# A change to a kernel

A Trainium2 kernel in raw Bass. Each change is traced through the code before it is run; then its result is given, and at the end why.

## The inputs

From the reference program:

~~~python
D_MODEL = 1024
BATCH = 1
SEQ = 256
DEPTH = 2
EXPAND = 2
D_INNER = EXPAND * D_MODEL
N_MEM = 256
EPS = 1e-6
NEG = -1e30
BIG = 1e30
POOL_WINDOWS = (2, 4, 8, 16)
POOL_WIDTH = 3 * D_INNER // 8
POOL_GROUP = POOL_WIDTH // len(POOL_WINDOWS)
RET_HEADS = 4
RET_DK = 128
RET_DV = 192
RET_CHUNK = 128
ROPE_BASE = 10000.0
MEM_HEADS = 4
MEM_DH = 128
MEM_WIDTH = MEM_HEADS * MEM_DH
NSA_HEADS = 12
NSA_KV = 2
NSA_HPG = NSA_HEADS // NSA_KV
NSA_DH = 128
CMP_BLOCK = 32
CMP_STRIDE = 16
CMP_HIDDEN = 256
SLC_BLOCK = 64
SLC_TOPK = 8
WINDOW = 512
NSA_QBLOCK = 32
REL_BUCKETS = 32
REL_MAX_DIST = 128
EVEN_SPLITS = (POOL_WIDTH, RET_HEADS * RET_DK, RET_HEADS * RET_DK, RET_HEADS * RET_DV, MEM_WIDTH, D_INNER)
ODD_SPLITS = (NSA_HEADS * NSA_DH,) + (NSA_KV * NSA_DH,) * 6 + (3 * NSA_HEADS, MEM_WIDTH, D_INNER)
EVEN_COLS = sum(EVEN_SPLITS)
ODD_COLS = sum(ODD_SPLITS)
GRID_W = 64
NA_HEADS = 8
NA_HEAD_DIM = 64
NA_WIN_ROWS = 8
NA_WIN_COLS = 16
MLA_HEADS = 8
MLA_Q_RANK = 384
def setup_inputs(seed=0):
    out = dict(first_inputs(seed))
    for name, value in second_inputs(seed + 1).items():
        if name != "x":
            out[name + "_2"] = value
    return out
def setup_inputs(seed=0):
    import zlib
    import numpy as np
    out = dict(_drawn_inputs(seed))
    spreads = {}
    factors = {'mem_norm_g': 8.0,
     'od_cmp_pe': 3.039,
     'od_cmp_b1': 8.0,
     'norm_mix_2': 7.392,
     'na_rpb_2': 6.171,
     'mla_q_norm_2': 8.0,
     'mla_kv_norm_2': 8.0,
     'norm_moe_2': 3.784,
     'norm_ple_2': 178.154,
     'norm_final_2': 181.211}
    for name, (base, spread) in spreads.items():
        noise = np.random.default_rng([zlib.crc32(name.encode()), seed]).standard_normal(out[name].shape)
        drawn = base * np.exp(spread * noise) if base else spread * noise
        out[name] = __import__('jax').numpy.asarray(drawn.astype(out[name].dtype))
    for name, factor in factors.items():
        out[name] = (out[name] * factor).astype(out[name].dtype)
    return out
~~~

## The kernel

This version passes the check below. Parts that the changes do not touch are left out, as marked.

~~~python
from contextlib import ExitStack
import numpy as np
import concourse.bass as bass
from concourse import mybir
ALU = mybir.AluOpType
ACT = mybir.ActivationFunctionType
F32 = mybir.dt.float32
AX = mybir.AxisListType.X
P = 128
T = 256
TT = T // P
D = 1024
KC = D // P
# ... lines 14 to 17 left out
RH, RDK, RDV = 4, 128, 192
HALFV = RDV // 2
MH = 4
NH, NKV, HPG = 12, 2, 6
CB, CS, NCMP = 32, 16, 15
BUCKETS = 32
WIN = (2, 4, 8, 16)
PAD = 16
# ... lines 26 to 28 left out
NAH, NAD = 8, 64
NADR, NADC = 15, 31
GRIDW = 64
MLH, MLN, MLR, MLV = 8, 64, 32, 64
QR, KVR = 384, 256
# ... lines 34 to 36 left out
GC_MEM, GC_EVEN, GC_ODD, GC_POOL, GC_B1, GC_L = 0, 8, 16, 24, 32, 36
GL = 29
GROWS = GC_L + LAYERS * GL
def const_arrays():
    i = np.arange(P)
    cols = [np.eye(P, dtype=np.float32)]
    at = {"ident": (0, P)}
    def put(name, a):
        a = np.asarray(a, np.float32).reshape(P, -1)
        at[name] = (sum(c.shape[1] for c in cols), a.shape[1])
# ... lines 47 to 57 left out
    first = np.arange(PAD)
# ... lines 59 to 77 left out
    hot = np.zeros((BUCKETS + 1, 512), np.float32)
    hot[bucket, np.arange(512)] = 1.0
# ... lines 80 to 85 left out
    def link(self, ins):
        self.n += 1
        ins.then_inc(self.sem, 1)
        self.eng.wait_ge(self.sem, self.base + self.n)
# ... lines 90 to 111 left out
def attention(heads, fill, s="S", t="T", v="V"):
    fill = list(fill)
    take = lambda: [fill.pop(0)] if fill else []
    out = [(s, 0)] + take()
    for h in range(heads):
        if h + 1 < heads:
            out += [(s, h + 1)]
        out += [(t, h)] + take() + [(v, h)]
    return out + fill
def proj(name, *idx):
# ... lines 122 to 135 stand in the diff
       + proj("o_q", 0) + [("cmpO", 0)]
       + [("NS", 0)] + proj("o_q", 1)
       + [e for h, f in enumerate([("o_gate", 0), ("o_q", 2), ("o_gate", 1), ("o_q", 3), ("o_gate", 2), ("o_q", 4),
                                   ("o_gate", 3), ("o_q", 5), ("o_gate", 4), ("o_gate", 5), None, None])
          for e in [("NT", h)] + ([("NS", h + 1)] if h + 1 < NH else [])
# ... lines 141 to 154 left out
def task_at(l, name, i):
# ... lines 156 to 158 left out
    k = LAYER_TASKS.index((name, i))
    b = k % PBANKS
# ... lines 161 to 173 stand in the diff
    if entry[0] == "proj":
        name, i = entry[1:]
        n = SHARE.get(name, 1)
# ... lines 177 to 188 left out
def slots_of(units, start=0):
    at = {}
    for u in units:
        at[u] = start
# ... lines 193 to 204 left out
def with_outs(plan):
    out = []
    for e in plan:
        if e[:2] == ("proj", "pool"):
            out += [("outu", 0, e[2]), e]
# ... lines 210 to 216 stand in the diff
                + [("outu", 1, i) for i in range(5, 8)] + [e]
            k = out.index(("proj", "o_gate", 5))
            out.insert(k + 1, ("outu", 1, 0))
            out.insert(out.index(("NT", NH - 2)) + 1, ("outu", 1, 1))
# ... lines 221 to 225 left out
def with_splits(plan, at):
# ... lines 227 to 233 left out
    for n, k in enumerate(tasks):
        unit = unit_of(plan[k])
        if unit[0] in SPLIT and unit not in HEADS + EARLY:
# ... lines 237 to 263 left out
def build(nc, a, out, at):
    ctx = ExitStack()
    with ctx:
# ... lines 267 to 275 left out
        banks = [ctx.enter_context(nc.psum_tensor(f"bank{i}", [P, 512], F32)) for i in range(8)]
# ... lines 277 to 284 left out
        def view(off, rows, *dims, start=0):
            n = int(np.prod(dims))
            v = big[start:start + rows, off:off + n]
            if len(dims) == 1:
                return v
            names = "abcd"[:len(dims)]
            return v.rearrange(f"p ({' '.join(names)}) -> p {' '.join(names)}",
                               **{c: d for c, d in zip(names, dims)})
# ... lines 293 to 295 left out
        u_at = take(TT * D)
        u = view(u_at, P, TT, D)
        uT_at = top[0]
        uT = view(take(KC * T), P, KC, T)
# ... lines 300 to 304 left out
        def con(name):
            o, n = at[name]
            return big[:, con_at + o:con_at + o + n]
        ident = con("ident")
        gT_at = take(GROWS)
        gT = view(gT_at, P, GROWS)
        gl = view(take(GL), P, GL)
        peT_at = take(64)
        th_at = take(1024)
# ... lines 314 to 319 left out
        G_at = take(20 * T)
        G = view(G_at, P, 20, T)
# ... lines 322 to 326 left out
        lastg = view(G_at, P, D)
        arena = top[0]
        rqT_at = take(2048)
        rqT, rkT = view(rqT_at, P, RH, T), view(rqT_at + 1024, P, RH, T)
# ... lines 331 to 344 stand in the diff
        gnr = view(gst + 32, P, 2, TT)
        rot = view(u_at, P, 2, TT, 4, 64)
        top[0] = arena
        qT_at = take(NH * T)
# ... lines 349 to 355 left out
        S_W = 528
# ... lines 357 to 369 left out
        yb = view(sx_at, P, TT, D)
# ... lines 371 to 379 left out
        Q = view(F_at, P, TT, MLH, MLN + MLR)
        ql, kvl = view(take(TT * QR), P, TT, QR), view(take(TT * KVR), P, TT, KVR)
# ... lines 382 to 406 left out
        pT = view(after_spare, P, TT, T)
# ... lines 408 to 415 stand in the diff
        rpb_out, biastile_out = sem("rpb_out"), sem("biastile_out")
# ... lines 417 to 423 left out
        rows_clear, setup_psum, setup_sb = sem("rows_clear"), sem("setup_psum"), sem("setup_sb")
# ... lines 425 to 436 left out
        qkT_psum, qkT_ready = sem("qkT_psum"), sem("qkT_ready")
        r_sc, r_att, r_o, r_var, r_rstd, r_on, r_tp, r_y = (
            sem("ret_" + n) for n in ("scores", "att", "o", "var", "rstd", "on", "oT_psum", "y"))
        pooled_ready = sem("pooled")
# ... lines 441 to 459 left out
        def done(eng, ins, s, n):
            ins.then_inc(s, 1)
            eng.wait_ge(s, n)
# ... lines 463 to 470 left out
        def wait_evicted(eng, l, name, i):
            _, b, n = task_at(l, name, i)
            eng.wait_ge(evict[b], n)
# ... lines 474 to 477 left out
        def slot_at(l, unit, second=False):
# ... lines 479 to 483 left out
        def split_at(l, unit):
            return SPLIT_FIRST.index(unit) if l is None else \
                len(SPLIT_FIRST) + SPLIT_LAYER.index(unit) + l * len(SPLIT_LAYER)
        def words_of(name, *i):
# ... lines 488 to 503 stand in the diff
                off = uT_at + (KC + c) * T
            return big_r[:, off:off + 2 * T].rearrange("p (k t) -> p k t", k=2)
# ... lines 506 to 514 left out
            return j if l is None else 3 + j + 3 * l
        def out_at(l, j):
# ... lines 517 to 523 stand in the diff
        @block.sync
        def _(sp):
# ... lines 526 to 529 left out
            e_off = dict(e_za=0, e_rq=768, e_rk=1280, e_rv=1792, e_xq=2560, e_gate=3072)
# ... lines 531 to 537 left out
            def load(src, rows, *dims, split=False):
                s, rnd, n = w.next()
                if n >= RING:
                    sp.wait_ge(begun, n - RING + 2 + (rnd - n // RING - 1) * RING)
                sp.dma_start(slot_view(s, rows, *dims), src).then_inc(units_in[s], 16)
                if split:
                    w.next()
            def tall(m, c0, n):
                load(m[:, c0:c0 + n].rearrange("(k p) c -> p k c", p=P), P, KC, n, split=name in SPLIT)
            def wide(m, r0, rows):
                load(m[r0:r0 + 2 * rows, :].rearrange("(k p) c -> p k c", p=rows), rows, 2, D, split=True)
            for unit in FIRST_UNITS:
                name, i = unit[0], unit[1]
# ... lines 551 to 560 stand in the diff
                    tall(a["od_w_in"][0], o_off[name], 3 * NH)
# ... lines 562 to 568 stand in the diff
                elif name == "cmp2":
                    load(a["od_cmp_w2"][0].rearrange("v (k p) c -> p (v k) c", p=P), P, 4, P)
# ... lines 571 to 581 left out
            def tall_l(m, l, n, c0, cols, r0=0, rows=None, split=False):
                rows = rows or n
                load(rows_of(m, l, n, r0, rows, c0, cols).rearrange("(k p) c -> p k c", p=P), P, rows // P, cols,
                     split=split)
            def deep(m, row, per):
                s, rnd, n = w.next()
                last = w.next()[2] if per == 4 else n
                sp.wait_ge(begun, last - RING + 2 + (rnd - n // RING - 1) * RING)
# ... lines 590 to 643 left out
        def _(pe):
            mm = nc.tensor.matmul
            w = Ring()
            class Unit:
# ... lines 648 to 668 left out
                def at(s, rows, *dims):
                    v = ring[0:rows, s.slot * SLOT:s.slot * SLOT + int(np.prod(dims))]
                    return v.rearrange("p (a b) -> p a b", a=dims[0])
# ... lines 672 to 679 left out
                def mark(s, ins):
                    if s.first:
                        if s.step:
                            ins.then_inc(begun, s.step)
                        s.first = False
                    return ins
            class Spare(Unit):
# ... lines 687 to 690 left out
                def at(s, rows, *dims):
                    return s.words
            unit = [None]
            def tr(dst, src):
                rows = src.shape[0]
                return nc.tensor.transpose(dst, src, ident[0:rows, 0:rows])
# ... lines 697 to 723 left out
            def product(dst, terms, start, stop):
                for n, (lhsT, rhs) in enumerate(terms):
                    ins = unit[0].mark(mm(dst, lhsT, rhs, start=start and n == 0, stop=stop and n == len(terms) - 1))
                return ins
            def feat(bank, n, src, k_n, chunks=2, wv=None):
                width = n // chunks
                for c in range(chunks):
                    cols = slice(c * width, (c + 1) * width)
                    for k in range(k_n):
                        if src is uT:
                            lo, hi = unit[0].parts(n)
                            wh, wl, xh, xl = hi[:, k, cols], lo[:, k, cols], uTh_r[:, k, :], uT_r[:, k, :]
                            if coming[0] is not None:
                                arrived(k)
                            terms = [(wh, xh), (wh, xl), (wl, xh)]
                        else:
                            terms = [((unit[0].at(P, k_n, n) if wv is None else wv)[:, k, cols], src[:, k, :])]
                        ins = product(bank[0:width, c * T:(c + 1) * T], terms, k == 0, k == k_n - 1)
                return ins
            def tok(bank, n, src, k_n):
                for t in range(TT):
                    toks = slice(t * P, (t + 1) * P)
                    for k in range(k_n):
# ... lines 747 to 751 left out
                            terms = [(xh, wh), (xl, wh), (xh, wl)]
                        else:
# ... lines 754 to 759 stand in the diff
                    unit[0] = Unit(l, (name, i) if name in SPLIT else None)
                if not isinstance(n, int) or n > 1:
# ... lines 762 to 764 left out
                bank, U = banks[b], unit[0]
                if name in ("e_mk", "o_mk"):
# ... lines 767 to 774 stand in the diff
                    ins = tok(bank, 3 * NH, uT, KC)
                elif name == "ql":
                    ins = tok(bank, 192, uT, KC)
# ... lines 778 to 786 stand in the diff
                        ins = U.mark(mm(bank[:, 0:384], lnq[:, kk, (i % 2) * P:(i % 2 + 1) * P], wv[:, kk, :],
                                        start=kk == 0, stop=kk == 2))
                elif name == "wkv":
                    wv = U.at(P, 2, 512)
                    if i % 3 < 2:
                        for hh in range(2):
                            c0 = (2 * (i % 3) + hh) * P
# ... lines 794 to 816 left out
            def scores(l, h, i, kind):
# ... lines 818 to 828 left out
                if kind == "ml" and h == 0:
                    pe.wait_ge(QT_ready, 4 * (l + 1))
                    pe.wait_ge(ln_ready, 4 * (l + 1))
                    for c in range(6):
                        wait_evicted(pe, l, "wkv", c)
# ... lines 834 to 1043 left out
            for j, plan in enumerate((EVEN, ODD_PE)):
                kind = "eo"[j]
                P_, _ = (e_P, e_pT) if j == 0 else (o_P, o_pT)
                for entry in plan:
# ... lines 1048 to 1060 left out
                    elif what == "bias":
                        pe.wait_ge(table_in, 32)
                        pe.wait_ge(setup_sb, 2)
                        mm(banks[3][0:NH, :], table, hot, start=True, stop=True).then_inc(setup_psum, 1)
# ... lines 1065 to 1070 left out
                    elif what == "qkT":
                        if h == 0:
# ... lines 1073 to 1075 left out
                            pe.wait_ge(pT_ready, MH)
# ... lines 1077 to 1083 left out
                        ins.then_inc(qkT_psum, 1)
                    elif what == "RS":
                        if h == 0:
                            pe.wait_ge(qkT_ready, 4)
                            pe.wait_ge(exp_done, 2 * MH)
                        if h >= 2:
                            pe.wait_ge(r_att, h - 1)
# ... lines 1091 to 1093 left out
                    elif what == "RO":
                        pe.wait_ge(r_att, h + 1)
                        if h == 0:
                            pe.wait_ge(pv_read, MH)
# ... lines 1098 to 1106 left out
                    elif what == "RT":
                        pe.wait_ge(r_on, h + 1)
                        if h < 2:
# ... lines 1110 to 1119 stand in the diff
                        pe.wait_ge(pT_ready, 2 * MH)
                        pe.wait_ge(pv_read, 2 * MH)
                        for kv in range(2):
                            pe.wait_ge(c_x, kv + 1)
                            for part in range(4):
                                U = Unit()
                                wv = U.at(P, KC, 256)
# ... lines 1127 to 1139 left out
                    elif what == "cmpO":
                        U = Unit()
                        wv = U.at(P, 4, P)
# ... lines 1143 to 1175 left out
            for l in range(LAYERS):
# ... lines 1177 to 1249 left out
                def batch(b):
# ... lines 1251 to 1260 left out
                    for q in range(BATCH):
                        m = l * NE + b * BATCH + q
                        for up in range(2):
                            for part in range(2):
# ... lines 1265 to 1267 left out
                                U = Spare(l, 2 * q + up) if spare else Unit(double=True)
                                wv = U.at(P, 4, D)
# ... lines 1270 to 1286 left out
                        for j in range(4):
                            U = Unit()
                            wv = U.at(P, 2, D)
# ... lines 1290 to 1308 left out
        def _(act):
            A = nc.scalar.activation
            act.dma_start(big[:, con_at:con_at + ncon], a["consts"]).then_inc(consts_in, 16)
            act.wait_ge(rows_clear, 2)
            def rows(name, r0, n, off, w=P):
                src = bass.AP(a[name].tensor, off, [[w, n], [1, w]])
# ... lines 1315 to 1321 stand in the diff
                for c, (name, n) in zip((0, 8, 16, 24, 27), (("norm_mix_2", 8), ("norm_moe_2", 8), ("norm_ple_2", 8),
                                                             ("mla_q_norm_2", 3), ("mla_kv_norm_2", 2))):
                    rows(name, r + c, n, l * n * P)
            act.dma_start(perow, a["od_cmp_pe"][0].rearrange("v l d -> (v l) d")).then_inc(rows_in, 16)
            act.dma_start(table[0:BUCKETS], a["rel_bias"]).then_inc(table_in, 16)
            act.dma_start(hot, a["hot"]).then_inc(table_in, 16)
            act.dma_start(decay.rearrange("p h t -> p (h t)"), a["decay"]).then_inc(decay_in, 16)
            def tile_ss(t, src, sums=ss):
                A(u[:, t, :], src, ACT.Square, accum_out=sums[:, t:t + 1]).then_inc(norm_ss[t], 1)
# ... lines 1331 to 1333 left out
            def split(l, *unit):
                s0, rnd, _ = slot_at(l, unit)
                s1, _, free = slot_at(l, unit, True)
# ... lines 1337 to 1339 left out
                n, r = words_of(*unit), rows_of_unit(unit)
                A(slot_words(s1, n, ring_r)[0:r], slot_words(s0, n)[0:r], ACT.Copy).then_inc(units_in[s1], 16)
# ... lines 1342 to 1355 stand in the diff
                        act.wait_ge(pv_read, MH + 2 * i + 2)
                    else:
# ... lines 1358 to 1360 left out
                A(g_high(j, c)[0:r], G[0:r, c:c + 2, :], ACT.Copy).then_inc(g_hi, 1)
# ... lines 1362 to 1377 left out
            def copy(dst, src, s):
                return A(dst, src, ACT.Copy).then_inc(s, 1)
            COPY = {
                "e_xq": lambda i, b: (e_xq[:, 2 * i:2 * i + 2, :], b), "e_mk": lambda i, b: (e_mk[:, 2 * i:2 * i + 2, :], b),
                "o_xq": lambda i, b: (o_xq[:, 2 * i:2 * i + 2, :], b), "o_mk": lambda i, b: (o_mk[:, 2 * i:2 * i + 2, :], b),
# ... lines 1383 to 1389 stand in the diff
                "o_q": lambda i, b: (qT[:, 2 * i:2 * i + 2, :], b),
                "naq": lambda i, b: (naq[:, 2 * i:2 * i + 2, :], b), "nak": lambda i, b: (nak[:, 2 * i:2 * i + 2, :], b),
                "nav": lambda i, b: (nav[:, :, 256 * i:256 * i + 256], b),
                "ql": lambda i, b: (ql[:, :, 192 * i:192 * i + 192], b[:, :, 0:192]),
# ... lines 1394 to 1396 left out
            TANH = {"o_gl": lambda i, b: (gts, b[:, :, 0:3 * NH]),
                    "ga": lambda i, b: (G[:, 2 * i:2 * i + 2, :], b),
                    "gb": lambda i, b: (G[:, 8 + 2 * i:10 + 2 * i, :], b)}
            def evacuate(l, name, i):
# ... lines 1401 to 1409 left out
                elif name in COPY:
                    wait_done(act, l, name, i)
                    if name == "e_za":
                        act.wait_ge(rows_clear, 3)
                        if i:
                            act.wait_ge(pooled_ready, i)
                    dst, src = COPY[name](i, b)
                    inc_evicted(A(dst, src, ACT.Copy), l, name, i)
                elif name in TANH:
                    wait_done(act, l, name, i)
                    dst, src = TANH[name](i, b)
                    inc_evicted(A(dst, src, ACT.Tanh, scale=0.5), l, name, i)
                elif name == "wq":
                    wait_done(act, l, name, i)
                    dst = Q[:, i % 2, 4 * (i // 2):4 * (i // 2) + 4, :]
# ... lines 1425 to 1637 left out
        def _(dve):
# ... lines 1639 to 1671 left out
            def gained(t):
                V.tensor_tensor(yb[:, t, :], x[:, t, :], finalg, ALU.mult).then_inc(y_ready, 1)
# ... lines 1674 to 1681 left out
            def split(l, *unit):
                s0, _, _ = slot_at(l, unit)
                s1, rnd, _ = slot_at(l, unit, True)
                dve.wait_ge(units_in[s1], 16 * rnd)
                n, r = words_of(*unit), rows_of_unit(unit)
                V.tensor_tensor(slot_words(s0, n, ring_r)[0:r], slot_words(s0, n)[0:r],
                                slot_words(s1, n, ring_r).bitcast(F32)[0:r], ALU.subtract).then_inc(lo_ready, 1)
            def split_gated(l, j, i):
                c, r = OUT_CHUNKS[j][i], OUT_ROWS[j][i][1]
                dve.wait_ge(g_hi, g_at(l, j, i) + 1)
                V.tensor_tensor(G_r[0:r, c:c + 2, :], G[0:r, c:c + 2, :], g_high(j, c).bitcast(F32)[0:r],
                                ALU.subtract).then_inc(g_split, 1)
            def rope_half(o1, o2, x1, x2, cos, sin, signal):
# ... lines 1695 to 1700 left out
                V.tensor_tensor(o2, t4[2], t4[3], ALU.add).then_inc(signal, 1)
# ... lines 1702 to 1705 left out
            def evacuate_task(l, name, i):
                bank = bank_of(l, name, i)
                b = bank[:, :].rearrange("p (t c) -> p t c", t=2)
                if name in G_OF:
                    rows, c = G_OF[name](i)
# ... lines 1711 to 1715 left out
                elif name in ("e_rq", "e_rk"):
# ... lines 1717 to 1723 left out
                    dst = rr[:, int(name == "e_rk"), :, 256 * i:256 * i + 256].rearrange(
                        "p t (h s c) -> p t h s c", h=2, s=2)
                    cc, ss_ = h4(rot[:, 0]), h4(rot[:, 1])
                    steps.link(V.tensor_tensor(dst[:, :, :, 0, :], cc[:, :, :, 0, :], ss_[:, :, :, 1, :], ALU.subtract))
                    inc_evicted(V.tensor_tensor(dst[:, :, :, 1, :], ss_[:, :, :, 0, :], cc[:, :, :, 1, :], ALU.add),
                                l, name, i)
# ... lines 1730 to 1740 stand in the diff
                    inc_evicted(ins, l, name, i)
                elif name in ("ya", "yb"):
# ... lines 1743 to 1748 left out
                    if name == "yb":
                        wait_evicted(dve, l, "yb", i)
                        V.tensor_tensor(G[:, 2 * i:2 * i + 2, :], G[:, 2 * i:2 * i + 2, :], g, ALU.add).then_inc(merged, 1)
                        dve.wait_ge(merged, 4 * l + i + 1)
                elif name == "wq" and i == 3:
                    for c in range(4):
                        wait_evicted(dve, l, "wq", c)
# ... lines 1756 to 1762 left out
                elif name == "pg":
# ... lines 1764 to 1766 left out
                    t, cols, th_ = i // 2, slice(512 * (i % 2), 512 * (i % 2 + 1)), view(th_at + 512 * (i % 2), P, 512)
                    steps.link(V.scalar_tensor_tensor(out=th_, in0=th_, scalar=1.0, in1=pwb[:, t, cols], op0=ALU.add,
                                                      op1=ALU.mult))
                    V.scalar_tensor_tensor(out=x[:, t, cols], in0=th_, scalar=0.5, in1=x[:, t, cols],
                                           op0=ALU.mult, op1=ALU.add).then_inc(x_ple, 1)
# ... lines 1772 to 1787 left out
            for j, plan in enumerate((EVEN_PLAN, ODD_PLAN_V)):
                for entry in plan:
# ... lines 1790 to 1792 left out
                    elif what == "norm":
# ... lines 1794 to 1798 left out
                        if h == 0:
                            dve.wait_ge(setup_psum, 1)
                            V.tensor_copy(gT, banks[3][:, 0:GROWS]).then_inc(setup_sb, 1)
# ... lines 1802 to 1814 left out
                    elif what == "bias":
                        dve.wait_ge(setup_psum, 2)
                        V.tensor_copy(brow, banks[3][0:NH, :]).then_inc(setup_sb, 1)
                        dve.wait_ge(setup_sb, 3)
                    elif what == "S":
                        smax(h, h + MH * j, P ** -0.5)
# ... lines 1821 to 1828 stand in the diff
                        if h == 0:
                            dve.wait_ge(decay_in, 16)
                            dve.wait_ge(qkT_psum, 4)
# ... lines 1832 to 1835 left out
                        steps.link(V.tensor_tensor(att[:, h % 2, 0, :], bk[:, 0:T], decay[:, h, :], ALU.mult))
                        done(dve, V.tensor_tensor(att[:, h % 2, 1, P:T], bk[:, T:T + P], decay[:, h, 0:P], ALU.mult),
# ... lines 1838 to 1845 stand in the diff
                        V.bn_aggr(gn2[:, h % 2, 1, :], gn6[:, h % 2, 1, :]).then_inc(r_var, 1)
# ... lines 1847 to 1853 stand in the diff
                                steps.link(ins)
# ... lines 1855 to 1863 stand in the diff
                        for kv in range(2):
                            wait_evicted(dve, None, ("o_kc", "o_vc")[kv], 0)
# ... lines 1866 to 1874 left out
                    elif what == "cmpO":
                        wait_evicted(dve, None, "o_gl", 0)
# ... lines 1877 to 1882 left out
                    elif what == "NS":
# ... lines 1884 to 1896 left out
                        V.scalar_tensor_tensor(
                            out=cs_, in0=banks[3][:, T:T + 2 * NCMP].rearrange("p (b c) -> p b c", b=2),
                            scalar=P ** -0.5, in1=strided(b0 + P + CB - 1, P, (-P, 2), (CS, NCMP)),
                            op0=ALU.mult, op1=ALU.add).then_inc(n_read, 1)
# ... lines 1901 to 1914 left out
                    elif what == "NV":
                        dve.wait_ge(n_pv, h + 1)
                        wait_evicted(dve, None, "o_gate", h // 2)
# ... lines 1918 to 1936 left out
            for l in range(LAYERS):
# ... lines 1938 to 2024 left out
                for r in range(CAP // 8):
                    src, dst = tk[r % 2], tk[(r + 1) % 2]
# ... lines 2027 to 2037 left out
                with dve.Fori(0, NE // BATCH) as b:
                    g4 = l * (NE // BATCH) + b
                    steps.enter(b, BATCH)
                    V.tensor_tensor(onehot, con("iota").unsqueeze(1).unsqueeze(1).broadcast_to([P, TT, BATCH, CAP]),
                                    idxT[:, :, bass.ds(b * BATCH, BATCH)].unsqueeze(3)
                                    .broadcast_to([P, TT, BATCH, CAP]), ALU.is_equal).then_inc(onehot_ready, 1)
# ... lines 2044 to 2062 left out
                for t in range(TT):
                    for half in range(2):
                        dve.wait_ge(scattered, 4 * NE * (l + 1) - 3 + 2 * t + half)
                        xs = x[:, t, half * 512:(half + 1) * 512]
                        V.tensor_tensor(xs, banks[2 * t + half][:, :], xs, ALU.add).then_inc(x_acc, 1)
# ... lines 2068 to 2092 left out
        def _(pool):
            g = nc.gpsimd
# ... lines 2095 to 2101 stand in the diff
                pool.wait_ge(norm_ss[t], norm_at(l, j) + 1)
                steps.link(g.tensor_scalar(ms[:, t:t + 1], ss[:, t:t + 1], 1.0 / D, EPS, ALU.mult, ALU.add))
# ... lines 2104 to 2119 left out
            def split(l, name, i):
                s0, _, _ = slot_at(l, (name, i))
                s1, rnd, _ = slot_at(l, (name, i), True)
                pool.wait_ge(units_in[s1], 16 * rnd)
                n = words_of(name, i)
                g.tensor_tensor(slot_words(s0, n, ring_r), slot_words(s0, n), slot_words(s1, n, ring_r).bitcast(F32),
                                ALU.subtract).then_inc(heads_low, 1)
# ... lines 2127 to 2130 left out
            for j, plan in enumerate((EVEN, ODD)):
                for entry in plan:
# ... lines 2133 to 2142 left out
                    elif what == "RO":
                        pool.wait_ge(r_var, h + 1)
                        steps.link(g.tensor_scalar(gnr[:, h % 2, :], gn2[:, h % 2, :, 1], EPS, None, ALU.add))
                        g.tensor_tensor(gnr[:, h % 2, :], gnr[:, h % 2, :], neghalf[:, 0:2], ALU.pow).then_inc(r_rstd, 1)
                    elif entry[1:2] == ("e_za",):
                        i = entry[2]
# ... lines 2149 to 2165 stand in the diff
                        fac = nfac[:, h % 2]
                        s_ = strided(base + S_W, P, (T, 2), (1, T))
                        g.tensor_tensor(s_, s_, fac[:, 1, 1:3].unsqueeze(2).broadcast_to([P, 2, T]),
                                        ALU.mult).then_inc(n_probs, 1)
            for l in range(LAYERS):
# ... lines 2171 to 2173 left out
                for h in range(NAH):
                    g.tensor_tensor(
# ... lines 2176 to 2178 left out
                        ALU.add).then_inc(nabias, 1)
# ... lines 2180 to 2193 left out
                with pool.Fori(0, NE // BATCH) as b:
                    for q in range(BATCH):
# ... lines 2196 to 2200 left out
                        g.tensor_tensor(prep, onehot[:, :, q, :].unsqueeze(2).broadcast_to([P, TT, 4, CAP]),
                                        affh[:, :, bass.ds(b * BATCH + q, 1)].unsqueeze(3)
                                        .broadcast_to([P, TT, 4, CAP]), ALU.mult).then_inc(slots_ready, 1)
# ... lines 2204 to 2212 left out
def kernel(**inputs):
# ... lines 2214 to 2216 left out
    consts, at, decay, hot = const_arrays()
# ... lines 2218 to 2225 left out
~~~

## The check

Each version is built for the chip and then run in the instruction-level simulator with its race detector on. The run must end, and the outputs must be finite and agree with the reference within bounds. A version can fail by a data race, a semaphore race, a deadlock, NaN or inf, wrong values, a read of memory that it has not written, or a refusal by the build. The simulator fills memory that was never written with NaN and refuses most reads of bytes that still belong to an earlier tile. The race detector takes semaphore waits and drains, with what follows from them, as order. Queue order serves between TensorE's matmuls and transposes, except in the row-tile case below; on another engine it does not order a compute instruction's write after an earlier compute instruction's read, whatever the distance. It also counts as data races, when nothing orders them, two engines on one PSUM bank and 32-partition quadrant, reads included; two matmuls from different row tiles of one tiling mode into one bank and quadrant; and two Pool instructions in which different Q7 cores both read or both write the same 16 partitions, the cores being counted from each operand's start partition. A wait on an engine's compute instruction covers its earlier compute instructions. Most reads of SBUF or PSUM bytes last written under another tensor's name are refused, padding included.

## Change 1, to the kernel above

~~~diff
--- before.py
+++ after.py
@@ -122,14 +122,14 @@
     return [("proj", name, i) for i in idx]
 EVEN = ([("norm", 0), ("normT", 0), ("norm", 1), ("uT", 0)] + proj("e_mk", 0) + [("normT", 1)]
         + proj("e_mk", 1) + proj("e_mv", 0) + [("bias", 0), ("uT", 1)] + proj("e_xq", 0, 1) + proj("e_mv", 1)
-        + attention(MH, proj("e_gate", 8, 9) + proj("e_rq", 0, 1) + proj("e_rk", 0))
+        + attention(MH, proj("e_gate", 6, 7) + proj("e_rq", 0, 1) + proj("e_rk", 0))
         + proj("e_rk", 1) + proj("e_rv", 0) + [("qkT", i) for i in range(4)] + proj("e_rv", 1, 2)
         + proj("e_za", 0)
-        + [("RS", 0)] + proj("e_gate", 4) + [("RS", 1), ("RO", 0)] + proj("e_gate", 5)
-        + [("RS", 2), ("RT", 0), ("RO", 1)] + proj("e_gate", 6) + proj("e_za", 1)
-        + [("RS", 3), ("RT", 1), ("RO", 2)] + proj("e_gate", 7, 0) + proj("e_za", 2)
-        + [("RT", 2), ("RO", 3)] + proj("e_gate", 1) + proj("e_za", 3)
-        + [("RT", 3)] + proj("e_gate", 2, 3) + proj("pool", 0, 1, 2, 3) + [("out", 0)])
+        + [("RS", 0)] + proj("e_gate", 3) + [("RS", 1), ("RO", 0)] + proj("e_gate", 4)
+        + [("RS", 2), ("RT", 0), ("RO", 1)] + proj("e_gate", 5) + proj("e_za", 1)
+        + [("RS", 3), ("RT", 1), ("RO", 2)] + proj("e_za", 2) + proj("e_gate", 0)
+        + [("RT", 2), ("RO", 3)] + proj("e_gate", 1)
+        + [("RT", 3)] + proj("e_gate", 2) + proj("pool", 0, 1, 2) + [("out", 0)])
 ODD = (proj("o_mk", 0) + [("T1", 2)] + proj("o_mk", 1) + proj("o_mv", 0) + [("uT", 2)] + proj("o_xq", 0, 1) + proj("o_mv", 1)
        + attention(MH, proj("o_gate", 6, 7) + proj("o_kc", 0) + proj("o_vc", 0) + proj("o_ks", 0))
        + proj("o_kw", 0) + [("cmp", 0)] + proj("o_vs", 0) + [("cmpT", 0)] + proj("o_vw", 0) + proj("o_gl", 0)
@@ -161,13 +161,13 @@
     before = len(range(b, len(FIRST_TASKS), PBANKS))
     per = len(range(b, len(LAYER_TASKS), PBANKS))
     return k, b, before + k // PBANKS + 1 + l * per
-OUT_ROWS = {0: [(1536 + 256 * i, P) for i in range(2)] + [(768 + 192 * i, HALFV) for i in range(4)]
-            + [(192 * i, HALFV) for i in range(4)],
+OUT_ROWS = {0: [(128 * c, P) for c in (12, 14, 6, 8, 10, 0, 2, 4)],
             1: [(128 * c, P) for c in (12, 14, 0, 2, 4, 6, 8, 10)],
             2: [(256 * i, P) for i in range(4)]}
 OUT_BANK = {0: 4, 1: 0, 2: 4}
-OUT_CHUNKS = {0: [16, 18, 8, 10, 12, 14, 0, 2, 4, 6], 1: [12, 14, 0, 2, 4, 6, 8, 10], 2: [0, 2, 4, 6]}
-SHARE = {"pool": 4, "wq": 2, "wkv": 3, "ya": 2, "yb": 2}
+OUT_CHUNKS = {0: [12, 14, 6, 8, 10, 0, 2, 4], 1: [12, 14, 0, 2, 4, 6, 8, 10], 2: [0, 2, 4, 6]}
+RET_CHUNKS = [(0,), (1, 2), (3,), (4, 5)]
+SHARE = {"pool": 3, "wq": 2, "wkv": 3, "ya": 2, "yb": 2}
 SPLIT = {"e_xq", "e_gate", "e_rq", "e_rk", "e_rv", "e_za", "o_xq", "o_gate", "o_q", "o_kc", "o_vc", "o_ks", "o_vs",
          "o_kw", "o_vw", "o_gl", "naq", "nak", "nav", "ql", "kvl", "kr", "ga", "gb", "pg", "out"}
 def units_of(entry):
@@ -210,7 +210,7 @@
         elif e[:2] == ("proj", "yb"):
             out += [e] + ([("outu", 2, e[2] - 1)] if e[2] else [])
         elif e == ("out", 0):
-            out += [("outu", 0, i) for i in range(4, 10)] + [e]
+            out += [("outu", 0, i) for i in range(3, 8)] + [e]
         elif e == ("out", 1):
             assert out[-2:] == [("NT", NH - 1), ("NV", NH - 1)]
             out[-2:] = [("outu", 1, 2), ("outu", 1, 3), ("NT", NH - 1), ("outu", 1, 4), ("NV", NH - 1)] \
@@ -331,14 +331,14 @@
         e_P, e_pT = view(rqT_at, P, 2, TT, T), view(rqT_at + 1024, P, 2, TT, T)
         xq_at = take(3072)
         e_xq, e_mk, e_mv = (view(xq_at + 1024 * i, P, *d) for i, d in enumerate([(4, T), (4, T), (TT, 512)]))
-        pooled = view(xq_at, HALFV, 8, T)
+        pooled = view(xq_at, P, 6, T)
         rr_at = take(2048)
         rr = view(rr_at, P, 2, TT, 512)
         att = view(rr_at, P, 2, TT, T)
-        on = view(rr_at + 1024, P, 2, TT, RDV)
+        on = view(u_at, P, TT, RH * RDV)
         rv = view(take(TT * RH * RDV), P, TT, RH * RDV)
         z_at = take(2 * 2 * (PAD + T))
-        zb = [view(z, HALFV, 2, PAD + T) for z in (z_at, xq_at + 2048, z_at + 2 * (PAD + T))]
+        zb = [view(z, P, 2, PAD + T) for z in (z_at, xq_at + 2048, z_at + 2 * (PAD + T))]
         decay = view(take(RH * T), P, RH, T)
         gst = take(2 * TT * 6 + 2 * TT * 2 + 8)
         gn6, gn2 = view(gst, P, 2, TT, 6), view(gst + 24, P, 2, TT, 2)
@@ -408,8 +408,8 @@
         grow = view(arena, P, P)
         perow = view(arena + 128, 64, P)
         table = view(G_at + 8 * T, BUCKETS + 1, NH)
-        hot = view(G_at + 8 * T + 16, BUCKETS + 1, 512)
-        brow = view(G_at + 10 * T + 16, NH, 512)
+        hot = view(G_at + 16 * T, BUCKETS + 1, 512)
+        brow = view(G_at + 18 * T, NH, 512)
         consts_in, mem_in, x_in, rows_in, table_in = (sem(n) for n in ("consts_in", "mem_in", "x_in", "rows_in", "table_in"))
         decay_in, biasrow_out, biasT_in, finalg_in, lastg_in = (
             sem(n) for n in ("decay_in", "biasrow_out", "biasT_in", "finalg_in", "lastg_in"))
@@ -488,16 +488,14 @@
             if name == "out":
                 return 2 * D
             i = i[0]
-            if name == "e_gate" and i < 8:
-                return KC * 2 * HALFV
-            return KC * {"e_za": 2 * HALFV, "o_gl": 3 * NH, "ql": 192, "kr": MLR}.get(name, 256)
+            return KC * {"o_gl": 3 * NH, "ql": 192, "kr": MLR}.get(name, 256)
         def rows_of_unit(unit):
             return OUT_ROWS[unit[1]][unit[2]][1] if unit[0] == "out" else P
         def g_at(l, j, i):
-            return (0, 10, 18 + 4 * (l or 0))[j] + i
+            return (0, 8, 16 + 4 * (l or 0))[j] + i
         def g_high(j, c):
             if j == 0:
-                off = rqT_at + c * T if c < 8 else rr_at + (c - 8) * T if c < 16 else th_at + (c - 16) * T
+                off = rqT_at + c * T if c < 8 else rr_at + (c - 8) * T
             elif j == 1:
                 off = biasT_at + c * T if c < NH else uT_at + c * T
             else:
@@ -517,7 +515,7 @@
             return j if l is None else 2 + l
         def layer_gains(l):
             return gT[:, GC_L + l * GL:GC_L + (l + 1) * GL]
-        G_OF = {"e_gate": lambda i: (HALFV, 2 * i) if i < 8 else (P, 16 + 2 * (i - 8)),
+        G_OF = {"e_gate": lambda i: (P, 2 * i),
                 "o_gate": lambda i: (P, 2 * i)}
         GATES = [t for t in FIRST_TASKS if t[0] in G_OF]
         block = ctx.enter_context(nc.Block())
@@ -551,10 +549,6 @@
                 if name in ("e_mk", "e_mv", "o_mk", "o_mv"):
                     m = a["ev_w_mem_kv"] if name[0] == "e" else a["od_w_mem_kv"]
                     tall(m[0], 512 * (name[2:] == "mv") + 256 * i, 256)
-                elif name == "e_za" or (name == "e_gate" and i < 8):
-                    tall(a["ev_w_in"][0], e_off[name] + 2 * HALFV * i, 2 * HALFV)
-                elif name == "e_gate":
-                    tall(a["ev_w_in"][0], e_off[name] + 1536 + 256 * (i - 8), 256)
                 elif name in e_off:
                     tall(a["ev_w_in"][0], e_off[name] + 256 * i, 256)
                 elif name == "o_gl":
@@ -562,7 +556,7 @@
                 elif name in o_off:
                     tall(a["od_w_in"][0], o_off[name] + 256 * i, 256)
                 elif name == "pool":
-                    load(a["ev_pool_w"][0].rearrange("g (c p) d -> p (g c) d", p=HALFV), HALFV, 8, 2 * HALFV)
+                    load(a["ev_pool_w"][0].rearrange("g c d -> (g c) d").rearrange("(k p) d -> p k d", p=P), P, 6, RDV)
                 elif name == "cmp1":
                     m = a["od_cmp_w1"][0, i // 4]
                     load(m[(i % 4) * 1024:(i % 4 + 1) * 1024, :].rearrange("(k p) c -> p k c", p=P), P, KC, 256)
@@ -754,6 +748,15 @@
                             terms = [(src[:, k, toks], unit[0].at(P, k_n, n)[:, k, :])]
                         ins = product(bank[:, t * T:t * T + n], terms, k == 0, k == k_n - 1)
                 return ins
+            def pool_chunk(dst, c, wv):
+                b, lower, upper = c - c % 3, slice(0, 64), slice(64, P)
+                even, odd = (lower, b + 1, slice(0, P), b), (upper, b + 1, slice(0, P), b + 2)
+                for r0, r1, (rows, kh, _, kf), c0 in {0: [(0, P, even, 0)], 1: [(0, 64, even, P), (64, P, odd, 0)],
+                                                      2: [(0, P, odd, 64)]}[c % 3]:
+                    cols = slice(c0, c0 + r1 - r0)
+                    ins = unit[0].mark(mm(dst[r0:r1], wv[rows, kh, cols], pooled[rows, kh, :], start=True, stop=False))
+                    ins = mm(dst[r0:r1], wv[:, kf, cols], pooled[:, kf, :], start=False, stop=True)
+                return ins
             def project(l, name, i):
                 k, b, n = task_at(l, name, i)
                 if i % SHARE.get(name, 1) == 0:
@@ -767,8 +770,6 @@
                     ins = feat(bank, 256, memT, KC)
                 elif name in ("e_mv", "o_mv"):
                     ins = tok(bank, 256, memT, KC)
-                elif name == "e_za" or (name == "e_gate" and i < 8):
-                    ins = feat(bank, 2 * HALFV, uT, KC)
                 elif name in ("e_rq", "e_rk", "e_rv", "o_vs", "o_vw", "nav", "kvl"):
                     ins = tok(bank, 256, uT, KC)
                 elif name == "o_gl":
@@ -778,9 +779,10 @@
                 elif name == "kr":
                     ins = tok(bank, MLR, uT, KC)
                 elif name == "pool":
-                    pe.wait_ge(pooled_ready, i + 1)
-                    wv = U.at(HALFV, 8, 2 * HALFV)
-                    ins = feat(bank, 2 * HALFV, pooled[:, 2 * i:2 * i + 2, :], 2, wv=wv[:, 2 * i:2 * i + 2, :])
+                    pe.wait_ge(pooled_ready, min(i + 2, 3))
+                    wv = U.at(P, 6, RDV)
+                    for c in range(2):
+                        ins = pool_chunk(bank[:, c * T:(c + 1) * T], 2 * i + c, wv)
                 elif name == "wq":
                     wv = U.at(P, 3, 384)
                     for kk in range(3):
@@ -1110,10 +1112,10 @@
                             pe.wait_ge(qkT_ready, 4)
                         else:
                             pe.wait_ge(r_y, h - 1)
-                        for c in range(2):
+                        for n, c in enumerate(RET_CHUNKS[h]):
                             for t in range(TT):
-                                ins = tr(banks[5 + h % 2][0:HALFV, c * T + t * P:c * T + (t + 1) * P],
-                                         on[:, h % 2, t, c * HALFV:(c + 1) * HALFV])
+                                ins = tr(banks[5 + h % 2][:, n * T + t * P:n * T + (t + 1) * P],
+                                         on[:, t, c * P:(c + 1) * P])
                         ins.then_inc(r_tp, 1)
                     elif what == "cmp":
                         pe.wait_ge(exp_done, 4 * MH)
@@ -1315,7 +1317,7 @@
                 act.dma_start(grow[r0:r0 + n, 0:w], src).then_inc(rows_in, 16)
             rows("mem_norm_g", GC_MEM, KC, 0)
             rows("norm_g", GC_EVEN, 2 * KC, 0)
-            rows("ev_pool_scale", GC_POOL, 8, 0, HALFV)
+            rows("ev_pool_scale", GC_POOL, 6, 0)
             rows("od_cmp_b1", GC_B1, 4, 0)
             for l in range(LAYERS):
                 r = GC_L + l * GL
@@ -1342,14 +1344,15 @@
             def split_gated(l, j, i):
                 c, r = OUT_CHUNKS[j][i], OUT_ROWS[j][i][1]
                 if j == 0:
-                    if i == 0:
-                        wait_evicted(act, None, "e_gate", 3)
                     if i < 2:
+                        act.wait_ge(qkT_psum, 4)
                         act.wait_ge(pv_read, 2 * i + 2)
-                    elif i < 6:
-                        act.wait_ge(r_y, i - 1)
+                    elif i < 5:
+                        if i == 2:
+                            act.wait_ge(r_att, RH)
+                        act.wait_ge(r_y, i)
                     else:
-                        wait_evicted(act, None, "pool", i - 6)
+                        wait_evicted(act, None, "pool", i - 5)
                 elif j == 1:
                     if i < 2:
                         wait_done(act, None, "o_gate", 5)
@@ -1383,7 +1386,7 @@
                 "e_mv": lambda i, b: (e_mv[:, :, 256 * i:256 * i + 256], b),
                 "o_mv": lambda i, b: (o_mv[:, :, 256 * i:256 * i + 256], b),
                 "e_rv": lambda i, b: (rv[:, :, 256 * i:256 * i + 256], b),
-                "e_za": lambda i, b: (zb[0][:, :, PAD:], b[0:HALFV]),
+                "e_za": lambda i, b: (zb[0][:, :, PAD:], b),
                 "o_kc": lambda i, b: (kvc[:, 0], b), "o_vc": lambda i, b: (kvc[:, 1], b),
                 "o_ks": lambda i, b: (ksw[:, 0], b), "o_kw": lambda i, b: (ksw[:, 1], b),
                 "o_vs": lambda i, b: (vsw[:, 0], b), "o_vw": lambda i, b: (vsw[:, 1], b),
@@ -1730,11 +1733,11 @@
                 elif name == "pool":
                     wait_done(dve, l, name, i)
                     if i == 0:
-                        wait_evicted(dve, None, "e_gate", 3)
+                        wait_evicted(dve, None, "e_gate", 2)
                     for c in range(2):
-                        g = G[0:HALFV, 2 * i + c, :]
-                        ins = V.scalar_tensor_tensor(out=g, in0=bank[0:HALFV, c * T:(c + 1) * T],
-                                                     scalar=gT[0:HALFV, GC_POOL + 2 * i + c:GC_POOL + 2 * i + c + 1],
+                        g = G[:, 2 * i + c, :]
+                        ins = V.scalar_tensor_tensor(out=g, in0=bank[:, c * T:(c + 1) * T],
+                                                     scalar=gT[:, GC_POOL + 2 * i + c:GC_POOL + 2 * i + c + 1],
                                                      in1=g, op0=ALU.mult, op1=ALU.mult)
                         if c == 0:
                             steps.link(ins)
@@ -1821,8 +1824,8 @@
                         recip(h, h + MH * j)
                     elif what == "V":
                         dve.wait_ge(pv_done, h + MH * j + 1)
-                        wait_evicted(dve, None, *(("e_gate", 8 + h // 2) if j == 0 else ("o_gate", 6 + h // 2)))
-                        g = G[:, (16 if j == 0 else 12) + h, :]
+                        wait_evicted(dve, None, *(("e_gate", 6 + h // 2) if j == 0 else ("o_gate", 6 + h // 2)))
+                        g = G[:, 12 + h, :]
                         done(dve, V.tensor_tensor(g, banks[7][:, (h % 2) * T:(h % 2 + 1) * T], g, ALU.mult),
                              pv_read, h + MH * j + 1)
                     elif what == "RS":
@@ -1838,8 +1841,6 @@
                              r_att, h + 1)
                     elif what == "RO":
                         dve.wait_ge(r_o, h + 1)
-                        if h >= 2:
-                            dve.wait_ge(r_tp, h - 1)
                         for t in range(TT):
                             steps.link(V.bn_stats(gn6[:, h % 2, t, :], banks[7][:, t * T:t * T + RDV]))
                         steps.link(V.bn_aggr(gn2[:, h % 2, 0, :], gn6[:, h % 2, 0, :]))
@@ -1847,7 +1848,7 @@
                         dve.wait_ge(r_var, h + 1)
                         dve.wait_ge(r_rstd, h + 1)
                         for t in range(TT):
-                            ins = V.tensor_scalar(on[:, h % 2, t, :], banks[7][:, t * T:t * T + RDV],
+                            ins = V.tensor_scalar(on[:, t, h * RDV:(h + 1) * RDV], banks[7][:, t * T:t * T + RDV],
                                                   gn2[:, h % 2, t, 0:1], gnr[:, h % 2, t:t + 1],
                                                   ALU.subtract, ALU.mult)
                             if t == 0:
@@ -1855,9 +1856,10 @@
                         done(dve, ins, r_on, h + 1)
                     elif what == "RT":
                         dve.wait_ge(r_tp, h + 1)
-                        wait_evicted(dve, None, "e_gate", 4 + h)
-                        g = G[0:HALFV, 8 + 2 * h:10 + 2 * h, :]
-                        done(dve, V.tensor_tensor(g, banks[5 + h % 2][0:HALFV, :].rearrange("p (k c) -> p k c", k=2), g,
+                        c, n = RET_CHUNKS[h][0], len(RET_CHUNKS[h])
+                        wait_evicted(dve, None, "e_gate", 3 + (c + n - 1) // 2)
+                        g = G[:, 6 + c:6 + c + n, :]
+                        done(dve, V.tensor_tensor(g, banks[5 + h % 2][:, 0:n * T].rearrange("p (k c) -> p k c", k=n), g,
                                                   ALU.mult), r_y, h + 1)
                     elif what == "cmp":
                         dve.wait_ge(pT_psum, 2 * MH)
@@ -2095,7 +2097,7 @@
             steps = Steps(pool, g_step)
             g.memset(grow, 0.0).then_inc(rows_clear, 1)
             g.memset(table, 1.0).then_inc(rows_clear, 1)
-            g.memset(view(z_at, HALFV, 4, PAD + T)[:, :, 0:PAD], 0.0).then_inc(rows_clear, 1)
+            g.memset(view(z_at, P, 4, PAD + T)[:, :, 0:PAD], 0.0).then_inc(rows_clear, 1)
             pool.wait_ge(consts_in, 16)
             neghalf = con("neghalf")
             def tile_norm(l, j, t):
@@ -2149,17 +2151,25 @@
                         wait_evicted(pool, None, "e_za", i)
                         if i == 0:
                             steps.link(g.memset(zb[1][:, :, 0:PAD], 0.0))
-                        s_, w_ = zb[0], 1
-                        for n in range(i + 1):
-                            d_ = zb[1 + n % 2]
-                            steps.link(g.tensor_tensor(d_[:, :, PAD:], s_[:, :, PAD:], s_[:, :, PAD - w_:PAD - w_ + T],
-                                                       ALU.add))
-                            s_, w_ = d_, 2 * w_
-                        first = con("invc")[0:HALFV, i * PAD:(i + 1) * PAD].unsqueeze(1).broadcast_to([HALFV, 2, PAD])
+                        z, b1, b2 = zb
+                        full, lower, upper = slice(0, P), slice(0, 64), slice(64, P)
+                        one, two = (z, b1, 1, [(full, 0, 2)]), (b1, b2, 2, [(full, 0, 2)])
+                        sums = {0: [one, (b1, b2, 2, [(upper, 1, 2)])],
+                                1: [one, two, (b2, b1, 4, [(full, 1, 2)])],
+                                2: [one, two, (b2, b1, 4, [(full, 0, 2)]),
+                                    (b1, b2, 8, [(upper, 0, 1), (full, 1, 2)])]}[i]
+                        for s_, d_, w_, parts in sums:
+                            for r, c0, c1 in parts:
+                                steps.link(g.tensor_tensor(d_[r, c0:c1, PAD:], s_[r, c0:c1, PAD:],
+                                                           s_[r, c0:c1, PAD - w_:PAD - w_ + T], ALU.add))
                         o = pooled[:, 2 * i:2 * i + 2, :]
-                        steps.link(g.tensor_scalar(o[:, :, PAD:], s_[:, :, 2 * PAD:], 1.0 / WIN[i], None, ALU.mult))
-                        steps.link(g.tensor_tensor(o[:, :, 0:PAD], s_[:, :, PAD:2 * PAD], first, ALU.mult))
-                        g.tensor_tensor(o, o, zb[0][:, :, PAD:], ALU.subtract).then_inc(pooled_ready, 1)
+                        for r, c, s_, n in {0: [(full, 0, b1, 0), (lower, 1, b1, 0), (upper, 1, b2, 1)],
+                                            1: [(full, 0, b2, 1), (full, 1, b1, 2)],
+                                            2: [(lower, 0, b1, 2), (upper, 0, b2, 3), (full, 1, b2, 3)]}[i]:
+                            steps.link(g.tensor_scalar(o[r, c, PAD:], s_[r, c, 2 * PAD:], 1.0 / WIN[n], None, ALU.mult))
+                            steps.link(g.tensor_tensor(o[r, c, 0:PAD], s_[r, c, PAD:2 * PAD],
+                                                       con("invc")[r, n * PAD:(n + 1) * PAD], ALU.mult))
+                        g.tensor_tensor(o, o, z[:, :, PAD:], ALU.subtract).then_inc(pooled_ready, 1)
                     elif what == "NT":
                         pool.wait_ge(n_fac, h + 1)
                         base = sx_at + (h % 2) * 2 * S_W
~~~

### Trace

1. Hunks in order.
- EVEN plan: gates renumbered 0..7, `e_za` 0..2, `pool` 0..2.
- OUT_ROWS, OUT_CHUNKS, RET_CHUNKS, SHARE: eight chunk pairs of 128 rows; pool shares one unit three times.
- `with_outs`: tail is `range(3, 8)`.
- Views: `pooled` [P,6,T], `on` moved to `u_at`, `zb` on 128 partitions.
- `hot` and `brow` moved to G+16T and G+18T.
- `words_of`, `g_at`, `g_high`, `G_OF` and the loads follow 256-wide units.
- PE: `pool_chunk`, pool waits, RT transposes by chunk.
- ACT: `split_gated` waits; `e_za` copies 128 rows.
- DVE: pool, V, RO (one wait removed), RT.
- Pool: wider memset, mixed-window sums.

2. Channels. The pool groups hold 192 channels, so chunk 1 is group 0 below partition 64 and group 1 above; chunk 4 likewise splits groups 2 and 3. For i=0, b1 is window 2, and b2 (window 4) is formed only for upper of chunk 1. The reads are chunk 0 from b1 n=0, lower 1 from b1 n=0, upper 1 from b2 n=1. For i=1, b2 is window 4 for chunk 2 and b1 becomes window 8 for chunk 3. For i=2, b1 is window 8 and b2 window 16 on upper of chunk 4 and all of chunk 5; lower of chunk 4 reads b1. Every part read was formed. Shapes agree: `o[r, c, PAD:]` and `s_[r, c, 2 * PAD:]` both have 240 columns.

3. Pads. `view(z_at, P, 4, PAD + T)` clears the pads of zb[0] and zb[2] on 128 partitions, and zb[1] is cleared at i=0. zb[1] spans 544 of the 1024 e_mv words, and pooled takes 1536 words, below xq_at+2048. No overlap and no unwritten pad.

4. Do half-partition Pool instructions clash with full ones? An operand starting at 64 counts its cores from there, so core 0 handles 64..79 there and core 4 in a full instruction. Each such instruction is inside `steps.link`, whose `wait_ge` follows it, and the full ones just before are linked too. The unlinked last subtraction is full-width, as is the next sum. That conflict is ordered by the waits.

5. zb[0] reuse: ACT does `act.wait_ge(pooled_ready, i)` before e_za i, and the last reader of z increments it. For PE, pool 0 needs chunks 0..2 (group 1 spans chunks 1 and 2), so value 2; pool 1 needs chunks 1..4, so 3; pool 2 needs 3. `min(i + 2, 3)` gives 2, 3, 3.

6. Weights. `(k p) d -> p k d` puts row 128k+p at wv[p,k]. For c=0: even half is lower of chunk 1, full chunk 0, columns 0:128. For c=1: rows 0:64 use columns 128:192 of group 0; rows 64:128 use upper of chunk 1 and full chunk 2, columns 0:64 of group 1. For c=2: columns 64:192. c=3..5 repeat with b=3. Each output region has start then stop before another start in the bank, so a cleared bit never meets an open sum. The slot holds 6·192=1152 words, against 2048 for 256-wide units.

7. Row tiles. The halves have K=64, at row 0 (lower) or row 64 (upper). In pool 1, c=2 issues an upper half with M=128, then K=128; c=3 issues a lower half with M=128, then K=128, all in one bank and all four quadrants. Are the upper and lower halves two row tiles of one tiling mode? They are, but a K=128 matmul, which covers both row tiles and is another mode, stands between them. The Trainium skill (TensorE: Matmul & The Clock Gate) states that matmuls start and end in program order, yet PSUM warns about different row tiles in one bank at once. The intervening matmul needs the rows of both, so the halves cannot overlap through it; whether the detector takes that chain as order is not printed. In pools 0 and 2 the cross pairs have M=128 against M=64, or lie in different quadrants. A residual risk stands here.

8. Retention. Head h fills `on` columns 192h..192h+191. RT0 needs 128 columns (head 0), RT1 reaches 384 (head 1), RT2 reaches 512 (inside head 2), RT3 reaches 768. RET_CHUNKS fits. Gates: RT0 reads G 6 (gate 3); RT1 reads G 7, 8 (gate 3+1=4); RT2 reads G 9 (gate 4); RT3 reads G 10, 11 (gate 5). The plan projects each before the RT. Bank reuse for h>=2 waits `r_y` h-1.

9. Was the removed `r_tp` wait needed? It protected the two-deep `on`; each head now has its own columns, so no head overwrites another. The new place shares bytes with `rot`, last read in e_rk evacuation by DVE; RS `steps.link` waits follow and cover those reads. PE reads of u for uT precede PE's RO in its queue, and DVE waits `r_o`. A later write of u by the next norm depends on x, hence on out 0 and RT3. This closes.

10. `split_gated` for j=0. Chunks 12, 14 copy into rr_at+1024..2047, which held rotated k; `qkT_psum` 4 covers its readers, and `on` has left. Chunk 6 goes to rqT_at+1536, read by score matmuls, guarded by `r_att` 4. Values r_y 2, 3, 4 match G pairs 6-7 (RT0, RT1), 8-9 (RT2), 10-11 (RT3). Chunk 8 overwrites att[0], last read in RO 2; r_y 3 follows r_on 3. Chunk 10 overwrites att[1] after r_y 4. Chunks 0, 2, 4 wait pool 0..2 evictions.

11. Order and counts. `with_outs` puts outu 0..2 before pool 0..2, then 3..7: all eight. g_at becomes 0, 8, 16+4l. ACT at outu 2 waits r_y 2, set by earlier DVE work, so no cycle. DVE does RT3 before split_gated 0, so PE's g_split wait also covers reads of banks 5..7. Ring handling between pool and outu units is partly left out.

12. Setup. G now uses chunks 0..15, so hot (16T..18T) and brow (18T..20T) fit exactly; table at 8T lies in gate 4's bytes, written long after the bias step. `ev_pool_scale` 6·128=768 fills rows 24..29, read at GC_POOL+0..5. The const `invc` rows are left out, but `put` gives it 128 rows.

13. Weighing: indices, values and waits agree throughout. The riskiest new access is the pair of half matmuls in pool 1; the K=128 matmul between them and the program order of matmuls close it physically. The forecast is a pass, with a PSUM race report as the main alternative.

Verdict before the run: it passes the check (chance of passing: 66 in 100).

### Result

The version failed with a data race.

~~~text
PsumBankConflict: PSUM bank conflict (core 0): PE WRITE(bank1) and the earlier PE WRITE(bank1) both use PSUM bank 1, partitions 0-31, and nothing orders them: the earlier instruction is PE instruction #1146 and engine PE is only synchronized with PE instructions through #1087. PSUM collision: two Tensor Engine matmuls from different row tiles (stationary operands at SBUF partitions 64 and 0, tiling mode 64x128) write the same PSUM bank quadrant (partitions 0-127 and 0-127) without ordering. The PE array runs different row tiles of one tiling mode concurrently; on trn2 this is NRT error 1004 (PSUM_COLLISION) at 4 or more fp32 columns per matmul and silently wrong sums at 1-2 columns.
Prior Instruction I-2228 :  PE Matmult wait:S[pooled]>=3 out=[dt.float32@bank1_set:[[512, 128], [1, 256]]] in=[dt.float32@big_set+1843844:[[28500, 64], [1, 256]], dt.float32@ring_set+1589504:[[24576, 64], [1, 128]]] start_tensor_calc=True stop_tensor_calc=False tile_size=(64, 128) tile_position=(64, 0) 
Current Instruction I-2230 :  PE Matmult out=[dt.float32@bank1_set+256:[[512, 128], [1, 256]]] in=[dt.float32@big_set+20612:[[28500, 64], [1, 256]], dt.float32@ring_set+17152:[[24576, 64], [1, 128]]] start_tensor_calc=True stop_tensor_calc=False tile_size=(64, 128) tile_position=(0, 0) 
~~~

## Trying a fix

Step 7 found this pair. The message's prior matmul, rows 64 to 127 waiting for `pooled` 3, is chunk 2's upper half in pool 1; the current one is chunk 3's lower half, mode 64x128 both, in bank1. The full matmul between them is no order, so `pool_chunk` calls sharing a bank need a completion wait.

~~~diff
--- before.py
+++ after.py
@@ -783,4 +783,7 @@
                     wv = U.at(P, 6, RDV)
                     for c in range(2):
+                        if c:
+                            ins.then_inc(r_tp, 1)
+                            pe.wait_ge(r_tp, RH + i + 1)
                         ins = pool_chunk(bank[:, c * T:(c + 1) * T], 2 * i + c, wv)
                 elif name == "wq":
~~~

The first chunk's last matmul raises `r_tp`, and the PE wait covers its earlier half matmul too. The four RT increments precede the pool tasks, so the counts are 5, 6 and 7, and each new increment follows those that the DVE waits counted. No wait depends on a later instruction. A left-out use of `r_tp`, or a second fault behind this one in the output splits or ring handling, is the remaining risk; a pass is more likely. Chance of passing: 77 in 100.

The patched version passed the check.

The pass confirms that a completion wait between the two chunks closes the reported race. The patch puts it in all three pool tasks. The first try's "`pool_chunk` calls sharing a bank need a completion wait" is too wide: the report concerns pool 1, and pools 0 and 2 pair 64x128 with 64x64 tiles. There it is more order than the check asks. The patched version was not run on a chip.

## Why change 1 failed

The deciding rule is in the check's text: queue order serves between TensorE's matmuls and transposes, except across row tiles of one tiling mode in one bank and quadrant. A full-row matmul in between is not counted as order. Before the change the pool products went through `feat` with `HALFV` rows, all operands starting at partition 0, so no two of them lay in different row tiles and queue order was enough.

On a chip it is unclear whether the full-row matmul keeps the halves apart. The Trainium skill's PSUM page reports measured collisions between row tiles of one tiling mode and leaves their synchronization to software.

The trace in hindsight. Step 7 found the exact pair, and its clearing of pools 0 and 2 agrees with the check's rule. It then rested on "the halves cannot overlap through it", an argument about the array from the rows that the middle matmul needs and the program order of starts and ends; for the check a full-row matmul between two row tiles does not order them. The check's own text excepts row tiles of one tiling mode in one bank and quadrant from queue order, so the step's "whether the detector takes that chain as order is not printed" is false. In the failing version `pool_chunk` holds no wait, and the loop `for c in range(2)` issues both chunks after a single `pe.wait_ge(pooled_ready, min(i + 2, 3))`, so nothing else could supply order.

Step 13 then turned the open question of step 7 into "close it physically" and ranked below a pass a report that no wait in the printed code prevents. The patched version supplies the wait inside that loop.

To carry over. When a change splits a matmul's contraction into parts that start at different partitions, list the (rows, M, bank, quadrants) of every pair issued without a drain or a semaphore wait that covers the earlier matmul's completion between them; in such a pair, two row tiles of one mode on one bank and quadrant are unordered for this detector even with a full-row matmul between them.
